# A change to a kernel

A Trainium2 kernel in Tile for eight cores. Each change is traced through the code before it is run; then its result is given, and at the end why.

## The inputs

From the reference program:

~~~python
D_MODEL = 1024
BATCH = 1
SEQ = 1024
DEPTH = 2
CHUNK = 64
N_MIXERS = 2
EPS = 1e-6
GM_BLOCK = 128
GM_HEADS = 8
GM_WIDTH = 2 * D_MODEL
GM_HEAD_DIM = GM_WIDTH // GM_HEADS
HG_EXPAND = 128
HG_HEADS = D_MODEL // HG_EXPAND
HG_KEY = HG_EXPAND
HG_VAL = D_MODEL // HG_HEADS
FFN_HIDDEN = 2816
CONV_WIDTH = 3
N_A = (DEPTH + 1) // 2
N_B = DEPTH // 2
kernel_name = "hybrid_gmlp_hgrn2_convffn_adaln"
_drawn_inputs = setup_float32
def setup_float32(seed: int = 0) -> dict:
    key = jax.random.key(0)
    ks = jax.random.split(key, 20)
    nrm = jax.random.normal
    f32 = jnp.float32
    D, F2 = D_MODEL, 2 * FFN_HIDDEN
    return {
        "x": nrm(ks[0], (BATCH, SEQ, D), f32),
        "c": nrm(ks[1], (BATCH, D), f32),
        "gm_w_in": nrm(ks[2], (N_A, D, 2 * GM_WIDTH), f32) * D ** -0.5,
        "gm_ln_g": 1.0 + 0.02 * nrm(ks[3], (N_A, GM_WIDTH), f32),
        "gm_ln_b": 0.02 * nrm(ks[4], (N_A, GM_WIDTH), f32),
        "gm_w_s": nrm(ks[5], (N_A, GM_HEADS, GM_BLOCK, GM_BLOCK), f32) * GM_BLOCK ** -0.5,
        "gm_b_s": 1.0 + 0.1 * nrm(ks[6], (N_A, GM_HEADS, GM_BLOCK), f32),
        "gm_w_out": nrm(ks[7], (N_A, GM_WIDTH, D), f32) * GM_WIDTH ** -0.5,
        "hg_w_in": nrm(ks[8], (N_B, D, 4 * D), f32) * D ** -0.5,
        "hg_lb": 0.5 * nrm(ks[9], (N_B, D), f32),
        "hg_gn_g": 1.0 + 0.02 * nrm(ks[10], (N_B, D), f32),
        "hg_w_out": nrm(ks[11], (N_B, D, D), f32) * D ** -0.5,
        "ffn_w_up": nrm(ks[12], (DEPTH, D, F2), f32) * D ** -0.5,
        "ffn_conv_w": nrm(ks[13], (DEPTH, CONV_WIDTH, F2), f32) * CONV_WIDTH ** -0.5,
        "ffn_conv_b": 0.02 * nrm(ks[14], (DEPTH, F2), f32),
        "ffn_w_down": nrm(ks[15], (DEPTH, FFN_HIDDEN, D), f32) * FFN_HIDDEN ** -0.5,
        "norm_g": 1.0 + 0.02 * nrm(ks[16], (DEPTH, 2, D), f32),
        "ada_w": nrm(ks[17], (DEPTH, D, 6 * D), f32) * D ** -0.5,
        "ada_b": 0.02 * nrm(ks[18], (DEPTH, 6 * D), f32),
        "final_g": 1.0 + 0.02 * nrm(ks[19], (D,), f32),
    }
def setup_float32(seed=0):
    import zlib
    import numpy as np
    out = dict(_drawn_inputs(seed))
    spreads = {}
    factors = {'gm_ln_g': 17.845,
     'gm_ln_b': 17.808,
     'hg_gn_g': 103.918,
     'ffn_conv_b': 21.807,
     'final_g': 24.319,
     'gm_b_s': 2.735}
    for name, (base, spread) in spreads.items():
        noise = np.random.default_rng([zlib.crc32(name.encode()), seed]).standard_normal(out[name].shape)
        drawn = base * np.exp(spread * noise) if base else spread * noise
        out[name] = __import__('jax').numpy.asarray(drawn.astype(out[name].dtype))
    for name, factor in factors.items():
        out[name] = (out[name] * factor).astype(out[name].dtype)
    return out
def setup_inputs():
    return {k: jnp.asarray(v).astype(jnp.bfloat16) for k, v in setup_float32(0).items()}
~~~

## The kernel

This version passes the check below. Parts that the changes do not touch are left out, as marked.

~~~python
import ml_dtypes
import numpy as np
import concourse.bass as bass
from concourse import mybir
from concourse.libnrt import CoreAddress, logical_to_physical_core_id
from concourse.replica_groups import get_dma_mask_from_physical
AF = mybir.ActivationFunctionType
ALU = mybir.AluOpType
F32 = mybir.dt.float32
BF = mybir.dt.bfloat16
ENG = mybir.EngineType
EPS = 1e-6
P = 128
T = 64
CORES = [list(range(8))]
LEVELS = [64, 32, 16, 8, 4, 2, 1]
LNEXP = "natural_log_exp_and_others"
def input_shard_spec():
    return {}
def _tables():
    t = np.arange(P)
    cum = np.zeros((P, 8, P), np.float32)
    mask = []
    for n, b in enumerate(LEVELS):
        blk = t // (2 * b)
        second = (t % (2 * b)) >= b
        mid = blk * 2 * b + b - 1
        for o in range(P):
            if second[o]:
                cum[:, n, o] = (t > mid[o]) & (t <= o)
            else:
                cum[:, n, o] = (t > o) & (t <= mid[o])
        m = (blk[:, None] == blk[None, :]) & ~second[:, None] & second[None, :]
        if n:
            mask.append(m[:, second].astype(np.float32))
    cum[:, 7, :] = t[:, None] <= t[None, :]
    mask.append(np.eye(P, dtype=np.float32))
    suf = (t[:, None] > t[None, :]).astype(np.float32)
    return np.concatenate(
        [np.eye(P, dtype=np.float32), suf, cum.reshape(P, -1)] + mask, axis=1
    ).astype(ml_dtypes.bfloat16)
def kernel(tc, ins, outs):
    nc = tc.nc
    out = outs[0]
    pid = nc.sync.partition_id()
    pida = nc.scalar.partition_id()
    mm_ = nc.tensor.matmul
    act = nc.scalar.activation
    V = nc.vector
    G = nc.gpsimd
    table = nc.inline_tensor(_tables(), name="own_tables")
    with (
        tc.manual_schedule(engines={ENG.PE, ENG.Activation, ENG.SP, ENG.DVE}),
        tc.sbuf_pool(name="const", bufs=1) as const,
        tc.sbuf_pool(name="wts", bufs=1) as wts,
        tc.sbuf_pool(name="act", bufs=1) as actp,
        tc.psum_pool(name="ps", bufs=1) as ps,
    ):
        def bank(name):
            return ps.tile([P, 512], F32, name=name, tag="mm", bufs=5)
        def bank_bf(name):
            return ps.tile([P, 1024], BF, name=name, tag="mm", bufs=5)
        def bank_acc(name):
            return ps.tile([P, 512], F32, name=name, tag="acc", bufs=3)
        recent = []
        sync_dep = mybir.DependencyInfo(mybir.DependencyClass.Sync, mybir.DependencyReason.DATA)
        def wload(dst, src, depth=3, after=None):
            i = nc.sync.dma_start(out=dst, in_=src)
            if len(recent) >= depth:
                tc.add_manual_dep(i.ins, recent[-depth].ins.name, sync_dep)
            if after is not None:
                tc.add_manual_dep(i.ins, after.ins.name, sync_dep)
            recent.append(i)
            return i
        row = lambda ap, n: ap.rearrange("(r p) -> r p", p=P)
        tabs = const.tile([P, 1792], BF, name="tabs")
        vecA = const.tile([P, P], BF, name="vecA")
        vecB = const.tile([1, P], BF, name="vecB")
        vec2 = const.tile([48, P], BF, name="vec2")
        V.memset(vecA[:], 0.0)
        vecM0 = const.tile([2, P], BF, name="vecM0")
        vecM = const.tile([10, P], BF, name="vecM")
        nc.scalar.dma_start(out=vecA[40:48, :], in_=row(ins["c"][0], 8))
        nc.scalar.dma_start(out=tabs[:, 0:128], in_=table[:, 0:128])
        nc.scalar.dma_start(out=vecA[0:32, :], in_=ins["norm_g"].rearrange("l s (r p) -> (l s r) p", p=P))
        ident = tabs[:, 0:128]
        m_suf = tabs[:, 128:256]
        m_cum = tabs[:, 256:1280].rearrange("p (l t) -> p l t", l=8)
        m_msk = tabs[:, 1280:1792]
        def load_ada(name, l, c0, n):
            t = wts.tile([P, 8, n], BF, name=name, tag="ada0a" if n == 256 else "ada")
            src = ins["ada_w"][l].rearrange("(kt p) c -> p kt c", p=P)
            m = 2 if n == 256 else 4
            def pieces(a, b, depth, after=None):
                for h in range(a, b):
                    k = slice(h * 8 // m, (h + 1) * 8 // m)
                    wload(t[:, k, :], src[:, k, bass.ds(pid * n + c0, n)], depth=depth, after=after)
            return t, pieces
        nc.scalar.dma_start(out=vecM0[:], in_=row(ins["ada_b"][0, bass.ds(pida * 256, 256)], 2))
        ada0a, go = load_ada("ada0a", 0, 0, 256)
        x_tok = const.tile([P, 1024], BF, name="x_tok", tag="two")
        def load_x(h):
            nc.sync.dma_start(out=x_tok[h * T:(h + 1) * T, :], in_=ins["x"][0, bass.ds(pid * T + h * 512, T), :])
        load_x(0)
        go(0, 2, 9)
        load_x(1)
        gm_in = wts.tile([P, 8, 2, 256], BF, name="gm_in", tag="win")
        src_gm = ins["gm_w_in"][0].rearrange("(kt p) (s c) -> p kt s c", p=P, s=2)
        def load_gm(s, after=None):
            for z in range(2):
                wload(gm_in[:, z * 4:z * 4 + 4, s, :], src_gm[:, z * 4:z * 4 + 4, s, bass.ds(pid * 256, 256)], depth=9,
                      after=after)
        load_gm(1)
        nc.sync.dma_start(out=vecM[0:4, :], in_=row(ins["ada_b"][0, bass.ds(pid * 512 + 2048, 512)], 4))
        nc.sync.dma_start(out=vecM[4:10, :], in_=row(ins["ada_b"][1, bass.ds(pid * 768, 768)], 6))
        gm_pool = tc.sbuf_pool(name="gm", bufs=1)
        gm = gm_pool.__enter__()
        ws_n = gm.tile([P, P], BF, name="ws_n")
        lng = gm.tile([P, 256], BF, name="lng")
        lnb = gm.tile([P, 256], BF, name="lnb")
        bs1 = gm.tile([1, P], BF, name="bs1")
        V.memset(vec2[:], 0.0)
        def small_loads():
            gd = nc.sync.dma_start
            gd(out=ws_n[:], in_=ins["gm_w_s"][0, bass.ds(pid, 1)].rearrange("o n m -> n (o m)"))
            gd(out=bs1[:], in_=ins["gm_b_s"][0, bass.ds(pid, 1), :])
            gd(out=lng[:], in_=ins["gm_ln_g"][0:1, bass.ds(pid * 256, 256)].to_broadcast([P, 256]))
            gd(out=lnb[:], in_=ins["gm_ln_b"][0:1, bass.ds(pid * 256, 256)].to_broadcast([P, 256]))
        def late_loads():
            gd = nc.sync.dma_start
            gd(out=vecB[0:1, :], in_=ins["hg_gn_g"][0:1, bass.ds(pid * 128, 128)])
            cw = ins["ffn_conv_w"].rearrange("l j (h c) -> (l j h) c", h=2)
            cb = ins["ffn_conv_b"].rearrange("l (h c) -> (l h) c", h=2)
            for t in range(3):
                sz = 128 if t < 2 else 96
                sl = bass.ds(pid * 352 + t * 128, sz)
                gd(out=vec2[t * 16:t * 16 + 12, :sz], in_=cw[:, sl])
                gd(out=vec2[t * 16 + 12:t * 16 + 16, :sz], in_=cb[:, sl])
        load_gm(0)
        ada0b, ada0b_go = load_ada("ada0b", 0, 2048, 512)
        ada0b_go(0, 2, 9)
        def big(name):
            return wts.tile([P, 8, 1024], BF, name=name, tag="w16", bufs=6)
        def load_kt(name, ap, k0, after=None):
            t = big(name)
            src = ap.rearrange("(kt p) c -> p kt c", p=P)
            for k in range(8):
                wload(t[:, k, :], src[:, k0 + k, :], after=after)
            return t
        def load_up(l, after=None):
            t = wts.tile([P, 8, 2, 352], BF, name=f"up{l}", tag="up")
            src = ins["ffn_w_up"][l].rearrange("(kt p) (h c) -> p kt h c", p=P, h=2)
            for h in range(2):
                for z in range(2):
                    wload(t[:, z * 4:z * 4 + 4, h, :], src[:, z * 4:z * 4 + 4, h, bass.ds(pid * 352, 352)], after=after)
            return t
        def load_down(l, i, after=None):
            src = ins["ffn_w_down"][l].rearrange("(r q) c -> q r c", q=352)
            sz = 128 if i < 2 else 96
            t = big(f"down{l}_{i}")
            for h in range(8):
                wload(t[:sz, h, :], src[i * 128:i * 128 + sz, h, :], after=after)
            return t
        ones = const.tile([P, P], BF, name="ones")
        V.memset(ones[:], 1.0)
        inv_d = const.tile([P, P], BF, name="inv_d")
        V.memset(inv_d[:], 1.0 / 1024)
        inv_h = const.tile([P, P], BF, name="inv_h")
        V.memset(inv_h[:], 1.0 / 128)
        epsc = const.tile([P, 1], F32, name="epsc")
        V.memset(epsc[:], EPS)
        zeros = const.tile([P, 512], BF, name="zeros")
        V.memset(zeros[:], 0.0)
        def warm(n):
            p = bank("warm")
            for _ in range(n):
                mm_(p[:], lhsT=ones[:], rhs=zeros[:], start=True, stop=True)
        mhalf = const.tile([P, 4], F32, name="mhalf")
        V.memset(mhalf[:], -0.5)
        nc.scalar.preload_act_table_set(LNEXP)
        cT = const.tile([P, P], F32, name="cT")
        mT = const.tile([P, 12], F32, name="mT")
        pt = bank_bf("pt_c")
        nc.tensor.transpose(pt[:, 0:P], vecA[:], ident)
        nc.tensor.transpose(pt[:, P:P + 2], vecM0[:], ident[0:2, 0:2])
        cond = const.tile([P, 8], BF, name="cond")
        cs = const.tile([P, 8], F32, name="cs")
        V.tensor_single_scalar(cs[:], pt[:, 40:48], -60.0, op=ALU.max)
        act(cs[:], cs[:], AF.Exp, scale=-1.0)
        act(cs[:], cs[:], AF.Ln, bias=1.0)
        act(cs[:], cs[:], AF.Exp, scale=-1.0)
        V.tensor_copy(out=cT[:, 0:48], in_=pt[:, 0:48])
        V.tensor_copy(out=mT[:, 0:2], in_=pt[:, P:P + 2])
        V.tensor_tensor(out=cond[:], in0=cs[:], in1=cT[:, 40:48], op=ALU.mult)
        xs = []
        def load_tokens(h):
            px = bank_bf(f"px{h}")
            for d in range(8):
                nc.tensor.transpose(px[:, d * T:(d + 1) * T], x_tok[h * T:(h + 1) * T, d * 128:(d + 1) * 128],
                                    ident[h * T:(h + 1) * T, h * T:(h + 1) * T])
            xT = actp.tile([P, 8, T], F32, name=f"xT{h}", tag=f"xT{h}", bufs=2)
            if h == 0:
                V.tensor_copy(out=xT[:].rearrange("p a b -> p (a b)"), in_=px[:, 0:512])
            else:
                act(xT[:].rearrange("p a b -> p (a b)"), px[:, 0:512], AF.Copy)
            xs.append(xT)
        load_tokens(0)
        def late_bias():
            pt = bank_bf("pt_m")
            nc.tensor.transpose(pt[:, 0:10], vecM[:], ident[0:10, 0:10])
            V.tensor_copy(out=mT[:, 2:12], in_=pt[:, 0:10])
        modv = {}
        sent = []
        gsv = {}
        def gains(l, s):
            g = const.tile([P, 8], F32, name=f"gs{l}{s}")
            V.scalar_tensor_tensor(out=g[:], in0=modv[l, 3 * s + 1], scalar=1.0,
                                   in1=cT[:, (l * 2 + s) * 8:(l * 2 + s) * 8 + 8], op0=ALU.add, op1=ALU.mult)
            gsv[l, s] = g
        def modulation(l, w, c0, nt, brow, name):
            pm = bank(f"pm_{name}")
            for j in range(nt):
                for k in range(8):
                    mm_(pm[:, j:j + 1], lhsT=w[:, k, j * 128:(j + 1) * 128], rhs=cond[:, k:k + 1],
                        start=(k == 0), stop=(k == 7))
            mloc = const.tile([P, nt], F32, name=f"ml_{name}")
            V.tensor_tensor(out=mloc[:], in0=pm[:, 0:nt], in1=mT[:, brow:brow + nt], op=ALU.add)
            mall = const.tile([P, 8, nt], F32, name=f"ma_{name}")
            with tc.collective(replica_groups=CORES, shared_outs=[mall[:]], sems=1) as cc:
                (s,) = cc.sems
                n = cc.remote_dma_broadcast_einops(mall[:], mloc[:], remote_sem=s, repeat="R p f -> S p R f")
                sent.append(cc.last_trigger)
                cc.wait_inc(s, n, acquire=[mall[:]])
            m = mall[:].rearrange("p r f -> p (r f)")
            for j in range(nt):
                modv[l, c0 + j] = m[:, j * 8:(j + 1) * 8]
        def bc(v, n=8):
            return v.unsqueeze(2).to_broadcast([P, n, T])
        def sumsq_mm(sq, name):
            ss = bank(f"ss_{name}")
            for d in range(8):
                mm_(ss[:, 0:T], lhsT=inv_d[:], rhs=sq[:, d, :], start=(d == 0), stop=(d == 7))
            return ss
        def rstd_act(ss, h, name):
            ln = actp.tile([P, T], F32, name=f"ln_{name}", tag=f"ln{h}")
            act(ln[:], ss[:, 0:T], AF.Ln, bias=epsc[:])
            rstd = actp.tile([P, T], F32, name=f"rstd_{name}", tag=f"rstd{h}")
            act(rstd[:], ln[:], AF.Exp, scale=-0.5)
            return rstd
        def squares(x, h, name):
            sq = actp.tile([P, 8, T], BF, name=f"sq_{name}", tag=f"sq{h}")
            for q in range(4):
                act(sq[:, 2 * q:2 * q + 2, :], x[:, 2 * q:2 * q + 2, :], AF.Square)
            return sq
        def pool_op(f):
            with tc.issue_after(sent[-1].ins):
                f()
        hps = [[actp.tile([P, 2, 8, T], BF, name=f"hp{h}{g}") for g in range(4)] for h in range(2)]
        def hk(h, k):
            return hps[h][k // 2][:, k % 2]
        def send(cc, h, g, hh, sem):
            n = cc.remote_dma_broadcast_einops(hps[h][g][:], hh[:, 2 * g:2 * g + 2, :], remote_sem=sem,
                                               repeat="R p d f -> S p d R f")
            sent.append(cc.last_trigger)
            cc.wait_inc(sem, n, acquire=[hps[h][g][:]])
        def modulated(h, xg, row, gain, shift, name, emit):
            hh = actp.tile([P, 8, T], BF, name=f"h_{name}", tag=f"h{h}")
            def product(g):
                sl = slice(2 * g, 2 * g + 2)
                by = row[:].unsqueeze(1).to_broadcast([P, 2, T]) if row is not None else bc(gain[:, sl], 2)
                V.tensor_tensor(out=xg[:, sl, :], in0=xg[:, sl, :], in1=by, op=ALU.mult)
            product(0)
            for g in range(4):
                if g < 3:
                    product(g + 1)
                sl = slice(2 * g, 2 * g + 2)
                V.tensor_tensor(out=hh[:, sl, :], in0=xg[:, sl, :], in1=bc(shift[:, sl], 2), op=ALU.add)
                emit(g, hh)
        def norm_start(h, l, s, name, on=lambda f: f(V)):
            sq = squares(xs[h], h, name)
            xg = actp.tile([P, 8, T], F32, name=f"xg_{name}", tag=f"xg{h}")
            on(lambda e: e.tensor_tensor(out=xg[:], in0=xs[h][:], in1=bc(gsv[l, s][:]), op=ALU.mult))
            return sq, xg
        def norm(h, l, s, name, begun=None):
            sq, xg = begun or norm_start(h, l, s, name)
            rstd = rstd_act(sumsq_mm(sq, name), h, name)
            with tc.collective(replica_groups=CORES, shared_outs=[t[:] for t in hps[h]], sems=4) as cc:
                modulated(h, xg, rstd, None, modv[l, 3 * s], name, lambda g, hh: send(cc, h, g, hh, cc.sems[g]))
        def acc_pair(name):
            return [bank_acc(f"{name}{g}") for g in range(2)]
        def residual(h, acc, l, s, name, dt=F32):
            xn = actp.tile([P, 8, T], dt, name=f"x_{name}", tag=f"xT{h}", bufs=2)
            m = modv[l, 3 * s + 2]
            for d in range(8):
                V.scalar_tensor_tensor(out=xn[:, d, :], in0=acc[d // 4][:, (d % 4) * T:(d % 4 + 1) * T],
                                       scalar=m[:, d:d + 1], in1=xs[h][:, d, :], op0=ALU.mult, op1=ALU.add)
            xs[h] = xn
        def proj(acc, w, r, first, last, sz=P, hook=None, at=0):
            order = [(k, d) for g in range(2) for k in range(8) for d in range(4 * g, 4 * g + 4)]
            if last:
                order = [(k, d) for d in range(8) for k in range(8)]
            for n, (k, d) in enumerate(order):
                if hook and n == at:
                    hook()
                mm_(acc[d // 4][:, (d % 4) * T:(d % 4 + 1) * T], lhsT=w[:sz, k, d * 128:(d + 1) * 128], rhs=r(k),
                    start=(first and n in (0, 32)), stop=(last and k == 7), skip_group_check=True)
        modulation(0, ada0a, 0, 2, 0, "0a")
        rst = []
        for h in range(2):
            if h:
                load_tokens(1)
            sq = squares(xs[h], h, f"g{h}")
            warm(2)
            rst.append(rstd_act(sumsq_mm(sq, f"g{h}"), h, f"g{h}"))
        warm(6)
        nc.scalar.preload_act_table(AF.Gelu)
        with tc.collective(replica_groups=CORES, shared_outs=[t[:] for h in range(2) for t in hps[h]], sems=8) as cc:
            for h in range(2):
                xg = actp.tile([P, 8, T], F32, name=f"xg_g{h}", tag=f"xg{h}")
                V.tensor_tensor(out=xg[:], in0=xs[h][:], in1=rst[h][:].unsqueeze(1).to_broadcast([P, 8, T]),
                                op=ALU.mult)
                if h == 0:
                    gains(0, 0)
                modulated(h, xg, None, gsv[0, 0], modv[0, 0], f"g{h}",
                          lambda g, hh: send(cc, h, g, hh, cc.sems[4 * h + g]))
        small_loads()
        late_loads()
        ada0b_go(2, 4, 3, sent[-1])
        wsT = gm.tile([P, P], BF, name="wsT")
        v2T = const.tile([P, 48], F32, name="v2T")
        def setup_gm():
            pw = bank_bf("pw")
            nc.tensor.transpose(pw[:, 0:P], ws_n[:], ident)
            V.tensor_copy(out=wsT[:], in_=pw[:, 0:P])
            V.memset(wsT[64:128, 0:64], 0.0)
        mixb = gm.tile([P, 256], BF, name="mixb")
        def setup_bias():
            pb = bank("pb")
            for j in range(2):
                mm_(pb[:, j * 128:(j + 1) * 128], lhsT=lnb[:, j * 128:(j + 1) * 128], rhs=wsT[:], start=True, stop=False)
                mm_(pb[:, j * 128:(j + 1) * 128], lhsT=ones[0:1, :], rhs=bs1[:], start=False, stop=True)
            V.tensor_copy(out=mixb[:], in_=pb[:, 0:256])
        def setup_rest():
            pt = bank_bf("pt_vec")
            nc.tensor.transpose(pt[:, 0:1], vecB[:], ident[0:1, 0:1])
            V.tensor_copy(out=cT[:, 40:41], in_=pt[:, 0:1])
            pt2 = bank_bf("pt_vec2")
            nc.tensor.transpose(pt2[:, 0:48], vec2[:], ident[0:48, 0:48])
            V.tensor_copy(out=v2T[:], in_=pt2[:, 0:48])
        vvs = [gm.tile([P, 4, 256], F32, name=f"vv{h}") for h in range(2)]
        uTs = [gm.tile([P, 2, 512], BF, name=f"uT{h}") for h in range(2)]
        stalls = [gm.tile([P, 8, 4, 2], F32, name=f"stall{h}") for h in range(2)]
        rts = [gm.tile([P, 8, P], BF, name=f"rt{h}") for h in range(2)]
        def gm_v(h):
            vv = vvs[h]
            st = gm.tile([P, 4, 2], F32, name=f"st{h}")
            bn = gm.tile([P, 4, 6], F32, name=f"bn{h}")
            pv = [bank(f"pv{h}{z}") for z in range(2)]
            order = [(b, k) for g in range(4) for b in range(4) for k in (2 * g, 2 * g + 1)]
            if h:
                order = [(b, k) for b in range(4) for k in range(8)]
            for b, k in order:
                mm_(pv[b // 2][:, (b % 2) * 256:(b % 2 + 1) * 256], lhsT=hk(h, k)[:, 2 * b:2 * b + 2, :],
                    rhs=gm_in[:, k, 1, :], start=(k + b % 2 == 0), stop=(k == 7), skip_group_check=True)
            for z in range(2):
                act(vv[:, 2 * z:2 * z + 2, :].rearrange("p a b -> p (a b)"), pv[z][:], AF.Gelu)
            for b in range(4):
                V.bn_stats(out=bn[:, b, :], in_=vv[:, b, :])
            for b in range(4):
                V.bn_aggr(out=st[:, b, :], in_=bn[:, b, :])
            with tc.collective(replica_groups=CORES, shared_outs=[stalls[h][:]], sems=1) as cc:
                n = cc.remote_dma_broadcast_einops(stalls[h][:].rearrange("p r b t -> p r (b t)"),
                                                   st[:].rearrange("p b t -> p (b t)"),
                                                   remote_sem=cc.sems[0], repeat="R p f -> S p R f")
                sent.append(cc.last_trigger)
                cc.wait_inc(cc.sems[0], n, acquire=[stalls[h][:]])
        def gm_u(h, j):
            pu = bank(f"pu{h}{j}")
            for k in range(8):
                mm_(pu[:], lhsT=gm_in[:, k, 0, j * 128:(j + 1) * 128], rhs=hk(h, k), start=(k == 0), stop=(k == 7))
            act(uTs[h][:, j, :], pu[:], AF.Gelu)
        mixes = [{}, {}]
        def gm_stats(h):
            S = stalls[h][:].rearrange("p r b t -> p b t r")
            acc = gm.tile([P, 4, 2], F32, name=f"sta{h}")
            V.tensor_reduce(out=acc[:], in_=S, op=ALU.add, axis=mybir.AxisListType.X)
            mu = gm.tile([P, 4], F32, name=f"mu{h}")
            V.tensor_single_scalar(mu[:], acc[:, :, 0], 0.125, op=ALU.mult)
            dv = gm.tile([P, 4, 8], F32, name=f"dv{h}")
            V.tensor_tensor(out=dv[:], in0=S[:, :, 0, :], in1=mu[:].unsqueeze(2).to_broadcast([P, 4, 8]),
                            op=ALU.subtract)
            V.tensor_tensor(out=dv[:], in0=dv[:], in1=dv[:], op=ALU.mult)
            d2 = gm.tile([P, 4], F32, name=f"d2{h}")
            V.tensor_reduce(out=d2[:], in_=dv[:], op=ALU.add, axis=mybir.AxisListType.X)
            V.tensor_tensor(out=d2[:], in0=d2[:], in1=acc[:, :, 1], op=ALU.add)
            V.tensor_scalar(out=d2[:], in0=d2[:], scalar1=0.125, scalar2=EPS, op0=ALU.mult, op1=ALU.add)
            rs = gm.tile([P, 4], F32, name=f"rsv{h}")
            pool_op(lambda: G.tensor_tensor(out=rs[:], in0=d2[:], in1=mhalf[:], op=ALU.pow))
            mixes[h].update(mu=mu, rs=rs)
        def gm_centre(h):
            vn = gm.tile([P, 4, 256], BF, name=f"vn{h}")
            for b in range(4):
                V.scalar_tensor_tensor(out=vn[:, b, :], in0=vvs[h][:, b, :], scalar=mixes[h]["mu"][:, b:b + 1],
                                       in1=lng[:], op0=ALU.subtract, op1=ALU.mult)
            mixes[h]["vn"] = vn
        def gm_weights(h):
            w = gm.tile([P, 4, P], BF, name=f"wsr{h}")
            V.tensor_tensor(out=w[:], in0=wsT[:].unsqueeze(1).to_broadcast([P, 4, P]),
                            in1=mixes[h]["rs"][:].unsqueeze(2).to_broadcast([P, 4, P]), op=ALU.mult)
            mixes[h]["w"] = w
        def gm_mix(h):
            vn, w = mixes[h]["vn"], mixes[h]["w"]
            gT = gm.tile([P, 8, 2, T], BF, name=f"gT{h}")
            for j in range(2):
                pS = bank(f"pS{h}{j}")
                mm_(pS[:], lhsT=ident, rhs=mixb[:, j * 128:(j + 1) * 128].unsqueeze(1).to_broadcast([P, 4, P]),
                    start=True, stop=False, skip_group_check=True)
                for b in range(4):
                    mm_(pS[:, b * 128:(b + 1) * 128], lhsT=vn[:, b, j * 128:(j + 1) * 128], rhs=w[:, b, :],
                        start=False, stop=(b == 3), skip_group_check=True)
                V.tensor_tensor(out=gT[:, :, j, :], in0=pS[:].rearrange("p (s t) -> p s t", t=T),
                                in1=uTs[h][:, j, :].rearrange("p (s t) -> p s t", t=T), op=ALU.mult)
            with tc.collective(replica_groups=CORES, shared_outs=[rts[h][:]], sems=1) as cc:
                n = cc.remote_dma_broadcast_einops(rts[h][:], gT[:].rearrange("p s j t -> p s (j t)"),
                                                   remote_sem=cc.sems[0], rearrange="R p S f -> S p R f")
                sent.append(cc.last_trigger)
                cc.wait_inc(cc.sems[0], n, acquire=[rts[h][:]])
        def gm_out(h, part, acc, hook=None, at=0):
            r = rts[h][:].rearrange("p r (j t) -> p (r j) t", j=2)
            proj(acc, w_out[part], lambda k: r[:, part * 8 + k, :], part == 0, part == 1, hook=hook, at=at)
        gm_v(0)
        setup_gm()
        gm_v(1)
        w_out = [load_kt(f"w_out{c}", ins["gm_w_out"][0], c * 8, after=sent[3]) for c in range(2)]
        up0 = load_up(0)
        ada1, ada1_go = load_ada("ada1", 1, 0, 768)
# ... lines 437 to 457 left out
        residual(0, acA, 0, 0, "r0A")
        nc.scalar.preload_act_table_set(LNEXP)
        acB = acc_pair("acB_gm")
        gm_out(1, 0, acB, hook=lambda: norm(0, 0, 1, "f0A"), at=40)
# ... lines 462 to 467 left out
        def up_mm(l, up, h, i, idle=0, hook=None):
            sz = 128 if i < 2 else 96
            pz = [bank(f"z{l}{h}{i}{s}") for s in range(2)]
            for _ in range(idle):
                mm_(pz[0][:], lhsT=ones[:], rhs=zeros[:], start=True, stop=True)
            order = [(s, k) for s in range(2) for k in range(8)]
            if i == 0:
                order = [(s, k) for k in range(8) for s in range(2)]
            for n, (s, k) in enumerate(order):
                if hook and n == 8:
                    hook()
                mm_(pz[s][:sz, :], lhsT=up[:, k, s, i * 128:i * 128 + sz], rhs=hk(h, k), start=(k == 0), stop=(k == 7))
            return pz
        def up_tile(l, up, h, i, s, hook=None, at=3):
            sz = 128 if i < 2 else 96
            p = bank(f"z{l}{h}{i}{s}")
            for k in range(8):
                if hook and k == at:
                    hook()
                mm_(p[:sz, :], lhsT=up[:, k, s, i * 128:i * 128 + sz], rhs=hk(h, k), start=(k == 0), stop=(k == 7))
            return p
        early[0, 0] = up_mm(0, up0, 0, 0)
        halo = const.tile([P, 6, 2], F32, name="halo")
        edge = const.tile([P, 6, 2], F32, name="edge")
        V.memset(halo[:], 0.0)
        v2 = v2T[:].rearrange("p (i c) -> p i c", c=16)
        def edges(l):
            taps = [v2[:, :, l * 6 + 2 * j:l * 6 + 2 * j + 2].unsqueeze(3) for j in range(2)]
            e, f = (t[:].rearrange("p (i s) t -> p i s t", s=2) for t in (edge, halo))
            V.tensor_tensor(out=e, in0=f, in1=taps[0].to_broadcast([P, 3, 2, 2]), op=ALU.mult)
            V.tensor_tensor(out=f[..., 0:1], in0=f[..., 1:2], in1=taps[1], op=ALU.mult)
            V.tensor_tensor(out=e[..., 0:1], in0=e[..., 0:1], in1=f[..., 0:1], op=ALU.add)
        def conv_start(l, h, i, pz, cv):
# ... lines 501 to 507 left out
            def tap(n):
                for s, a in enumerate(pz):
                    V.scalar_tensor_tensor(out=ts[s][:sz, n:], in0=a[:sz, :512 - n], scalar=w[s][2 - n],
                                           in1=ts[s][:sz, n:], op0=ALU.mult, op1=ALU.add)
                    if h == 0 and n == 2:
                        V.tensor_copy(out=halo[:sz, i * 2 + s, :], in_=a[:sz, 510:512])
                    if h == 1 and n == 2:
                        V.tensor_tensor(out=ts[s][:sz, 0:2], in0=ts[s][:sz, 0:2], in1=edge[:sz, i * 2 + s, :],
                                        op=ALU.add)
                return ts
            tap(1)
            return lambda: tap(2)
        def conv(l, h, i, pz, cv):
            return conv_start(l, h, i, pz, cv)()
        def ffn(l, up, start_loads, gate, mid, after, join):
            with tc.sbuf_pool(name=f"ffn{l}", bufs=1) as fp:
                rT = [[fp.tile([P, 8, T], BF, name=f"rT{h}{i}") for i in range(3)] for h in range(2)]
                def cv(name):
                    return fp.tile([P, 512], F32, name=name, tag="cv", bufs=4)
                def up_half(h, pre={}):
                    with tc.collective(replica_groups=CORES, shared_outs=[t[:] for t in rT[h]], sems=3) as cc:
                        for i in range(3):
                            sz = 128 if i < 2 else 96
                            tg, tv = pre[i] if i in pre else conv(l, h, i, early.pop((h, i), None) or up_mm(l, up, h, i), cv)
                            ge = fp.tile([P, 512], BF, name=f"ge{h}{i}", tag="ge", bufs=2)
                            act(ge[:sz], tg[:sz], AF.Gelu)
                            g = fp.tile([P, 8, T], BF, name=f"gg{h}{i}", tag="gg", bufs=4)
                            mul = lambda e: e.tensor_tensor(out=g[:sz].rearrange("p a b -> p (a b)"), in0=ge[:sz],
                                                            in1=tv[:sz], op=ALU.mult)
                            if i < 2:
                                pool_op(lambda: mul(G))
# ... lines 539 to 551 left out
                if l == 0:
                    gains(1, 0)
                    gains(1, 1)
                nc.scalar.preload_act_table_set(LNEXP)
                def down_part(h, i, acc, hook=None, at=0):
                    sz = 128 if i < 2 else 96
                    proj(acc, loads[i], lambda k: rT[h][i][:sz, k, :], i == 0, i == 2, sz, hook, at)
# ... lines 559 to 568 left out
        hg_in = wts.tile([P, 8, 4, 128], BF, name="hg_in", tag="win")
        spare = []
        def loads0(go):
            r = [load_down(0, i, after=go) for i in range(3)]
            spare.append(r[1])
            wload(tabs[:, 128:1792], table[:, 128:1792])
            src = ins["hg_w_in"][0].rearrange("(kt p) (s c) -> p kt s c", p=P, s=4)
            for s in (1, 2, 0, 3):
                wload(hg_in[:, :, s, :], src[:, :, s, bass.ds(pid * 128, 128)])
            return r
        def mid0():
            modulation(1, ada1, 0, 6, 6, "1")
        def tok_major(h, s, make=bank):
            p = make(f"pt{h}{s}")
            for g in range(4):
                for b in range(4):
                    for k in (2 * g, 2 * g + 1):
                        mm_(p[:, b * 128:(b + 1) * 128], lhsT=hk(h, k)[:, 2 * b:2 * b + 2, :], rhs=hg_in[:, k, s, :],
                            start=(k + b == 0), stop=(k == 7), skip_group_check=True)
            return p
        abs_ = {}
        def gate_floor(h, pf, pool, tag):
            abs_[h] = pool.tile([P, 512], F32, name=f"ab{h}", tag=tag)
            V.tensor_single_scalar(abs_[h][:], pf[:], -60.0, op=ALU.max)
        def early_f():
            gate_floor(0, tok_major(0, 1), wts, "ada0a")
        def to_hg(h):
            begun = norm_start(h, 1, 0, f"hg{h}")
            if h:
                early_f()
            norm(h, 1, 0, f"hg{h}", begun)
        def to_f0(cv):
            ts = conv(0, 0, 0, early.pop((0, 0)), cv)
            norm(1, 0, 1, "f0B", begun)
            return {0: ts}
        ffn(0, up0, loads0, sent[-3], mid0, to_hg, to_f0)
        with tc.sbuf_pool(name="hg", bufs=1) as hg:
            def flat(ap):
                return ap.rearrange("p a b -> p (a b)")
            def pair(name, shape, dt=BF, bufs=2):
                return [hg.tile(shape, dt, name=f"{name}{h}", tag=name, bufs=bufs) for h in range(2)]
# ... lines 610 to 613 left out
            kq = [hg.tile([P, 1024], BF, name=f"kq{h}") for h in range(2)]
            kT = [t[:, 0:512] for t in kq]
            qs = [t[:, 512:1024] for t in kq]
            E = [wts.tile([P, 8, 512], BF, name="EA", tag="ada"), hg.tile([P, 8, 512], BF, name="EB")]
            stb = pair("stb", [P, 4, P])
            ro = pair("ro", [P, 8, T])
            st = wts.tile([P, 8, P], F32, name="st", tag="ada0a")
            def feat_major(h, s, make=bank, hook=None, at=3):
                p = make(f"pqg{h}{s}")
                for k in range(8):
                    if hook and k == at:
                        hook()
                    mm_(p[:], lhsT=hg_in[:, k, s, :], rhs=hk(h, k), start=(k == 0), stop=(k == 7))
                return p
            def gates(h):
                ab = abs_[h]
                act(ab[:], ab[:], AF.Exp, scale=-1.0)
                act(flat(lf[h][:]), ab[:], AF.Ln, bias=1.0)
                act(ab[:], flat(lf[h][:]), AF.Exp, scale=-1.0)
            def keys(h):
                V.tensor_scalar(out=flat(kt[h][:]), in0=abs_[h][:], scalar1=-1.0, scalar2=1.0, op0=ALU.mult,
                                op1=ALU.add)
            def floor(p, dst):
                V.tensor_single_scalar(dst, p[:], -60.0, op=ALU.max)
            def sigmoid(h, s, dst):
                e = const.tile([P, 512], F32, name=f"sg{h}{s}", tag="two")
                act(e[:], dst, AF.Exp, scale=-1.0)
                act(e[:], e[:], AF.Ln, bias=1.0)
                r = hg.tile([P, 512], BF, name=f"sgb{h}{s}", tag="sgb", bufs=2)
                act(r[:], e[:], AF.Exp, scale=-1.0)
                return r
            def expo_mm(h, c):
                pe = [bank(f"pe{h}{c}{g}") for g in range(2)]
                for g in range(2):
                    mm_(pe[g][:], lhsT=lf[h][:, c, :], rhs=m_cum[:, g * 4:g * 4 + 4, :], start=True, stop=True)
                def rest(gs=range(2)):
                    for g in gs:
                        act(E[h][:, g * 4:g * 4 + 4, c * 128:(c + 1) * 128],
                            pe[g][:].rearrange("p (l t) -> p l t", l=4), AF.Exp, scale=-1.0)
                return rest
            def expo(h, c):
                expo_mm(h, c)()
            dec = [hg.tile([P, 4], F32, name=f"dec{h}") for h in range(2)]
            khat = {}
            def transp(h):
                pk = ps.tile([P, 1024], BF, name=f"pk{h}", tag="mm" if h else "acc", bufs=5 if h else 3)
                for c in range(4):
                    nc.tensor.transpose(pk[:, c * 128:(c + 1) * 128], kt[h][:, c, :], ident)
                V.tensor_copy(out=kT[h], in_=pk[:, 0:512])
            def decays(h):
                psf = bank(f"psf{h}")
                mm_(psf[:], lhsT=m_suf, rhs=lf[h][:], start=True, stop=True)
                ptot = bank(f"ptot{h}")
                for c in range(4):
                    mm_(ptot[:, c:c + 1], lhsT=lf[h][:, c, :], rhs=ones[:, 0:1], start=True, stop=True)
                kh = khat[h] = hg.tile([P, 4, P], BF, name=f"khat{h}", tag="khat")
                act(flat(kh[:]), psf[:], AF.Exp, scale=-1.0)
                act(dec[h][:], ptot[:, 0:4], AF.Exp, scale=-1.0)
                pool_op(lambda: G.tensor_tensor(out=kh[:], in0=kh[:], in1=kt[h][:], op=ALU.mult))
            def states_mm(h):
                pkv = (bank if h else bank_acc)(f"pkv{h}")
                for c in range(4 - h):
                    mm_(pkv[:, c * 128:(c + 1) * 128], lhsT=khat[h][:, c, :], rhs=vt[h][:, c, :],
                        start=True, stop=True)
                return pkv
            def advance(h, c, pkv):
                n = h * 4 + c
                src = pkv[:, c * 128:(c + 1) * 128]
                if n == 0:
                    V.tensor_copy(out=st[:, 1, :], in_=src)
                elif n < 7:
                    V.scalar_tensor_tensor(out=st[:, n + 1, :], in0=st[:, n, :], scalar=dec[h][:, c:c + 1],
                                           in1=src, op0=ALU.mult, op1=ALU.add)
                if c == 2:
                    c0 = 1 - h
                    pool_op(lambda: G.tensor_copy(out=stb[h][:, c0:, :], in_=st[:, h * 4 + c0:h * 4 + 4, :]))
            def halves(ap, b):
                return ap.rearrange("p (n two b) -> p n two b", two=2, b=b)
            def scale(h, z, a=0, b=7):
                ts = slice(z * 256, (z + 1) * 256)
                f = kq[h][:, z * 256:z * 256 + 1]
                for n in range(a, b):
                    w = LEVELS[n]
                    e = E[h][:, n, ts].rearrange("p (n two b) -> p n two b", two=2, b=w)
                    v = bass.AP(f.tensor, f.offset, [f.ap[0], (2 * w, 128 // w), (512 + w, 2), (1, w)])
                    V.tensor_tensor(out=e, in0=e, in1=v, op=ALU.mult)
                if b == 7:
                    pool_op(lambda: G.tensor_tensor(out=E[h][:, 7, ts], in0=E[h][:, 7, ts], in1=qs[h][:, ts], op=ALU.mult))
            def top(h, make, idle=0):
                pl = make(f"pl{h}")
                for _ in range(idle):
                    mm_(pl[:], lhsT=ones[:], rhs=zeros[:], start=True, stop=True)
                for c in range(4):
                    o = c * 128
                    mm_(pl[0:T, c * T:(c + 1) * T], lhsT=E[h][:, 0, o:o + T], rhs=E[h][:, 0, o + T:o + 128],
                        start=True, stop=True)
                w = hg.tile([T, 4, T], BF, name=f"w64{h}", tag="w64")
                act(flat(w[:]), pl[0:T, 0:4 * T], AF.Copy)
                return w
            def scores_mm(h, c, make=bank):
                cs = slice(c * 128, (c + 1) * 128)
                pc = make(f"pc{h}{c}")
                for n, b in enumerate(LEVELS):
                    if n:
                        mm_(pc[:, (n - 1) * T:n * T], lhsT=E[h][:, n, cs], rhs=halves(E[h][:, n, cs], b)[:, :, 1, :],
                            start=True, stop=True)
                mm_(pc[:, 384:512], lhsT=kT[h][:, cs], rhs=qs[h][:, cs], start=True, stop=True)
                return pc
            def scores(h, c, pc):
                W = hg.tile([P, 512], BF, name=f"W{h}{c}", tag="W", bufs=4)
                V.tensor_tensor(out=W[:], in0=pc[:], in1=m_msk, op=ALU.mult)
                return W
            def outs_mm(h, c, W, w64, po):
                o = po[:, c * 128:(c + 1) * 128]
                mm_(o, lhsT=vt[h][:, c, :], rhs=W[:, 384:512], start=(c == 0), stop=False, skip_group_check=True)
                mm_(o[:, T:], lhsT=vt[h][0:T, c, :], rhs=w64[:, c, :], start=False, stop=False, skip_group_check=True)
                for n, b in enumerate(LEVELS):
                    if n:
                        mm_(halves(o, b)[:, :, 1, :], lhsT=vt[h][:, c, :], rhs=W[:, (n - 1) * T:n * T],
                            start=False, stop=(n == 6 and h + c == 0), skip_group_check=True)
            def carry_mm(h, po):
                for c in range(1 - h, 4):
                    mm_(po[:, c * 128:(c + 1) * 128], lhsT=stb[h][:, c, :], rhs=E[h][:, 7, c * 128:(c + 1) * 128],
                        start=False, stop=True, skip_group_check=True)
            def gnorm(h, po):
                sq = hg.tile([P, 512], BF, name=f"sqo{h}", tag="khat")
                act(sq[:], po[:], AF.Square)
                def rest():
                    pss = bank(f"pss{h}")
                    mm_(pss[:], lhsT=inv_h[:], rhs=sq[:], start=True, stop=True)
                    og = hg.tile([P, 8, T], BF, name=f"og{h}", tag="kt", bufs=2)
                    V.scalar_tensor_tensor(out=flat(og[:]), in0=po[:], scalar=cT[:, 40:41], in1=gsil[h][:],
                                           op0=ALU.mult, op1=ALU.mult)
                    rs = hg.tile([P, 512], F32, name=f"rs{h}", tag="rs")
                    act(rs[:], pss[:], AF.Ln, bias=epsc[:])
                    act(rs[:], rs[:], AF.Exp, scale=-0.5)
                    V.tensor_tensor(out=flat(og[:]), in0=flat(og[:]), in1=rs[:], op=ALU.mult)
                    with tc.collective(replica_groups=CORES, shared_outs=[ro[h][:]], sems=1) as cc:
                        n = cc.remote_dma_broadcast_einops(ro[h][:], og[:], remote_sem=cc.sems[0],
# ... lines 753 to 756 left out
            go = sent[-5]
            hg_out = load_kt("hg_out", ins["hg_w_out"][0], 0, after=go)
            up1 = load_up(1)
            down1 = [big(f"down1_{i}") for i in range(3)]
            def load_down1(a, b, after=None):
                src = ins["ffn_w_down"][1].rearrange("(r q) c -> q r c", q=352)
                for n in range(a, b):
                    i, h = divmod(n, 8)
                    sz = 128 if i < 2 else 96
                    wload(down1[i][:sz, h, :], src[i * 128:i * 128 + sz, h, :], after=after)
            load_down1(0, 4)
            def silu(dst, r, e):
                e.tensor_tensor(out=dst, in0=dst, in1=r[:], op=ALU.mult)
            def values(h):
                p = tok_major(h, 2, bank_acc)
                def rest():
                    if h:
                        act(flat(vt[h][:]), p[:], AF.Copy)
                    else:
                        V.tensor_copy(out=flat(vt[h][:]), in_=p[:])
                return rest
# ... lines 778 to 843 left out
            def late_scores():
                w64.append(top(1, bank))
                pcs = [scores_mm(1, 2, bank_acc), scores_mm(1, 3)]
                Ws.extend(scores(1, 2 + c, pcs[c]) for c in range(2))
                pkv = states_mm(1)
                for c in range(3):
                    advance(1, c, pkv)
# ... lines 851 to 853 left out
            cvs = wts.tile([P, 4, 512], F32, name="cvs", tag="ada")
# ... lines 855 to 867 left out
        def to_f1(cv):
            residual(1, acB, 1, 0, "rhB")
            begun = norm_start(1, 1, 1, "f1B")
            early[0, 2] = [up_tile(1, up1, 0, 2, 0, lambda: norm(1, 1, 1, "f1B", begun), 5)]
            early[0, 2].append(up_tile(1, up1, 0, 2, 1))
            pre[1] = tap()
            return pre
        fin_pool = tc.sbuf_pool(name="fin", bufs=1)
        fin = fin_pool.__enter__()
        grow = fin.tile([T, 1024], BF, name="grow")
        nc.sync.dma_start(out=grow[:], in_=ins["final_g"][:].unsqueeze(0).to_broadcast([T, 1024]))
        def final_start(h, pt):
            x = xs[h]
            sq = squares(x, h, f"fin{h}")
            pss = bank(f"ss_fin{h}")
            for d in range(8):
                nc.tensor.transpose(pt[0:T, d * 128:(d + 1) * 128], x[:, d, :], ident)
            for d in range(8):
                mm_(pss[0:T, 0:1], lhsT=sq[:, d, :], rhs=inv_d[:, 0:1], start=(d == 0), stop=(d == 7))
            rstd = fin.tile([T, 2], F32, name=f"rstd_fin{h}")
            act(rstd[:, 0:1], pss[0:T, 0:1], AF.Ln, bias=epsc[0:T])
            act(rstd[:, 1:2], rstd[:, 0:1], AF.Exp, scale=-0.5)
            return rstd
        to_root = []
        def final_send(h, pt, rstd):
            y = fin.tile([T, 1024], BF, name=f"y{h}")
# ... lines 894 to 900 left out
            for g in range(4):
                V.scalar_tensor_tensor(out=y[:, sl[g]], in0=pt[0:T, sl[g]], scalar=rstd[:, 1:2], in1=grow[:, sl[g]],
                                       op0=ALU.mult, op1=ALU.mult)
            for arm in tc.SwitchCoreId([ENG.Pool]):
                rank = arm.logical % 8
# ... lines 906 to 916 left out
        def final(h):
            pt = bank_bf(f"py{h}")
            final_send(h, pt, final_start(h, pt))
        ffn(1, up1, lambda go: down1, None, lambda: None, final, to_f1)
        to_root[0].__exit__(None, None, None)
        fin_pool.__exit__(None, None, None)
~~~

## The check

Each version is built for the chip and then run in the instruction-level simulator with its race detector on. The run must end, and the outputs must be finite and agree with the reference within bounds. A version can fail by a data race, a semaphore race, a deadlock, NaN or inf, wrong values, a read of memory that it has not written, or a refusal by the build. The simulator fills memory that was never written with NaN and refuses most reads of bytes that still belong to an earlier tile. Tile gives a tile its slot at its first write; tiles of one tag take their slots in the order in which the code first writes them, while other ready work may be reordered; a deadlock over slots is found when the kernel is built.

## Change 1, to the kernel above

~~~diff
--- before.py
+++ after.py
@@ -74,14 +74,15 @@
             return i
         row = lambda ap, n: ap.rearrange("(r p) -> r p", p=P)
         tabs = const.tile([P, 1792], BF, name="tabs")
-        vecA = const.tile([P, P], BF, name="vecA")
+        vecA = const.tile([72, P], BF, name="vecA")
+        vecM0 = vecA[32:34, :]
+        vecC = vecA[64:72, :]
         vecB = const.tile([1, P], BF, name="vecB")
         vec2 = const.tile([48, P], BF, name="vec2")
-        V.memset(vecA[:], 0.0)
-        vecM0 = const.tile([2, P], BF, name="vecM0")
         vecM = const.tile([10, P], BF, name="vecM")
-        nc.scalar.dma_start(out=vecA[40:48, :], in_=row(ins["c"][0], 8))
+        nc.scalar.dma_start(out=vecC, in_=row(ins["c"][0], 8))
         nc.scalar.dma_start(out=tabs[:, 0:128], in_=table[:, 0:128])
+        nc.scalar.preload_act_table_set(LNEXP)
         nc.scalar.dma_start(out=vecA[0:32, :], in_=ins["norm_g"].rearrange("l s (r p) -> (l s r) p", p=P))
         ident = tabs[:, 0:128]
         m_suf = tabs[:, 128:256]
@@ -96,7 +97,7 @@
                     k = slice(h * 8 // m, (h + 1) * 8 // m)
                     wload(t[:, k, :], src[:, k, bass.ds(pid * n + c0, n)], depth=depth, after=after)
             return t, pieces
-        nc.scalar.dma_start(out=vecM0[:], in_=row(ins["ada_b"][0, bass.ds(pida * 256, 256)], 2))
+        nc.scalar.dma_start(out=vecM0, in_=row(ins["ada_b"][0, bass.ds(pida * 256, 256)], 2))
         ada0a, go = load_ada("ada0a", 0, 0, 256)
         x_tok = const.tile([P, 1024], BF, name="x_tok", tag="two")
         def load_x(h):
@@ -177,21 +178,18 @@
                 mm_(p[:], lhsT=ones[:], rhs=zeros[:], start=True, stop=True)
         mhalf = const.tile([P, 4], F32, name="mhalf")
         V.memset(mhalf[:], -0.5)
-        nc.scalar.preload_act_table_set(LNEXP)
         cT = const.tile([P, P], F32, name="cT")
         mT = const.tile([P, 12], F32, name="mT")
+        warm(8)
         pt = bank_bf("pt_c")
-        nc.tensor.transpose(pt[:, 0:P], vecA[:], ident)
-        nc.tensor.transpose(pt[:, P:P + 2], vecM0[:], ident[0:2, 0:2])
+        nc.tensor.transpose(pt[:, 0:8], vecC, ident[64:72, 64:72])
         cond = const.tile([P, 8], BF, name="cond")
         cs = const.tile([P, 8], F32, name="cs")
-        V.tensor_single_scalar(cs[:], pt[:, 40:48], -60.0, op=ALU.max)
+        V.tensor_single_scalar(cs[:], pt[:, 0:8], -60.0, op=ALU.max)
+        V.tensor_copy(out=cT[:, 48:56], in_=pt[:, 0:8])
         act(cs[:], cs[:], AF.Exp, scale=-1.0)
         act(cs[:], cs[:], AF.Ln, bias=1.0)
         act(cs[:], cs[:], AF.Exp, scale=-1.0)
-        V.tensor_copy(out=cT[:, 0:48], in_=pt[:, 0:48])
-        V.tensor_copy(out=mT[:, 0:2], in_=pt[:, P:P + 2])
-        V.tensor_tensor(out=cond[:], in0=cs[:], in1=cT[:, 40:48], op=ALU.mult)
         xs = []
         def load_tokens(h):
             px = bank_bf(f"px{h}")
@@ -205,6 +203,12 @@
                 act(xT[:].rearrange("p a b -> p (a b)"), px[:, 0:512], AF.Copy)
             xs.append(xT)
         load_tokens(0)
+        V.tensor_tensor(out=cond[:], in0=cs[:], in1=cT[:, 48:56], op=ALU.mult)
+        pt = bank_bf("pt_n")
+        nc.tensor.transpose(pt[:, 0:2], vecM0, ident[32:34, 32:34])
+        nc.tensor.transpose(pt[:, 2:34], vecA[0:32, :], ident[0:32, 0:32])
+        V.tensor_copy(out=mT[:, 0:2], in_=pt[:, 0:2])
+        V.tensor_copy(out=cT[:, 0:32], in_=pt[:, 2:34])
         def late_bias():
             pt = bank_bf("pt_m")
             nc.tensor.transpose(pt[:, 0:10], vecM[:], ident[0:10, 0:10])
@@ -312,7 +316,7 @@
             sq = squares(xs[h], h, f"g{h}")
             warm(2)
             rst.append(rstd_act(sumsq_mm(sq, f"g{h}"), h, f"g{h}"))
-        warm(6)
+        warm(4)
         nc.scalar.preload_act_table(AF.Gelu)
         with tc.collective(replica_groups=CORES, shared_outs=[t[:] for h in range(2) for t in hps[h]], sems=8) as cc:
             for h in range(2):
@@ -357,8 +361,6 @@
             bn = gm.tile([P, 4, 6], F32, name=f"bn{h}")
             pv = [bank(f"pv{h}{z}") for z in range(2)]
             order = [(b, k) for g in range(4) for b in range(4) for k in (2 * g, 2 * g + 1)]
-            if h:
-                order = [(b, k) for b in range(4) for k in range(8)]
             for b, k in order:
                 mm_(pv[b // 2][:, (b % 2) * 256:(b % 2 + 1) * 256], lhsT=hk(h, k)[:, 2 * b:2 * b + 2, :],
                     rhs=gm_in[:, k, 1, :], start=(k + b % 2 == 0), stop=(k == 7), skip_group_check=True)
~~~

### Trace

1. The diff by hunk.
 - Hunk 1: `vecA` shrinks from `[P, P]` to `[72, P]`; `vecM0` becomes `vecA[32:34, :]` and `vecC` is `vecA[64:72, :]`. The old `vecM0` tile and `V.memset(vecA[:], 0.0)` go. `c` loads into `vecC`, and `preload_act_table_set(LNEXP)` moves up between two DMAs of the Activation queue.
 - Hunk 2: the bias DMA writes `vecM0`, now a view.
 - Hunk 3: the old preload goes, `warm(8)` is added, `pt_c` holds only the `c` transpose in columns 0:8, `cT[:, 48:56]` receives `c`, and three V operations leave.
 - Hunk 4: after `load_tokens(0)` come the `cond` product, a new bank `pt_n` of tag "mm" with two transposes into columns 0:2 and 2:34, and copies into `mT` and `cT[:, 0:32]`.
 - Hunk 5: `warm(6)` becomes `warm(4)`.
 - Hunk 6: `gm_v(1)` takes the interleaved order of `gm_v(0)`.

2. Without the memset, is any unwritten byte of `vecA` read? The DMAs write rows 0:32 (`norm_g`: 2·2·8 = 32 rows), 32:34 (256 values, two rows) and 64:72 (eight rows). The readers are `vecC` (64:72), `vecM0` (32:34) and `vecA[0:32, :]`. Rows 34:64 have no reader. The three row sets are disjoint, and each reader matches its writer exactly, so the NaN question is answered by these lines.

3. Operand legality of the transposes. `vecC` and `ident[64:72, 64:72]` both start at partition 64; `vecM0` and `ident[32:34, 32:34]` at 32; `vecA[0:32, :]` and `ident[0:32, 0:32]` at 0. All are permitted PE row starts, and each diagonal block of the identity is itself an identity, loaded by `tabs[:, 0:128]`. Contractions are 8, 2 and 32; the outputs are 128×8, 128×2 and 128×32. In bf16, columns 2:34 start at byte 4 with an even count of 32, so each two-element word is aligned. Shapes and alignment hold.

4. Does a name keep its old meaning? `cond` formerly read `cT[:, 40:48]`; it now reads `cT[:, 48:56]`, written by `V.tensor_copy(out=cT[:, 48:56], in_=pt[:, 0:8])` earlier on V. `cT` is 128 columns wide. `setup_rest` later writes column 40, which nothing else now uses. `gains` reads at most columns 0:32, filled from `pt[:, 2:34]`. `modulation(0, ada0a, ...)` comes after both copies, and its `mT[:, 0:2]` comes from `pt[:, 0:2]`. Rebinding `pt` follows the `pt_c` reads in program text. Values agree with the old layout.

5. Could the new order of V and PE wait in a circle? PE order is warm(8), the `c` transpose, eight `x_tok` transposes, the two in `pt_n`, then `modulation`. V order is max, copy of `c`, copy of `xT0`, the product, the two copies. The product needs the three `act` calls on `cs`, which need the max, which needs `pt_c`. The `xT0` copy needs `px0` and the sync-queue load of `x`. None needs a later item. `warm` uses `ones` and `zeros`, memset above it. Tag "mm" has five slots: `warm`, `pt_c`, `px0`, `pt_n`, `pm_0a` are first written in that order; later takers find the `warm` slot released after its last matmul. No cycle appears.

6. Moving the preload: the next `act` is the `Exp` on `cs`, in the same set. No activation of another set stands between on the printed lines; the first `AF.Gelu` preload comes after the norms.

7. `gm_v(1)` by hand. Trips: (b0,k0), (b0,k1), (b1,k0), (b1,k1), (b2,k0)... A middle trip is (b2,k4); the last is (b3,k7). `start=(k + b % 2 == 0)` is true at (b0,k0) for `pv[0]` and at (b2,k0) for `pv[1]`, each the first write into its bank. (b1,k0) at columns 256:512 finds clear bits and overwrites; later trips add. No second start clears an open group. Each trip reads `hk(1, k)`, gated by the arrivals declared for `hps[1][g]`. The sum per output still covers k = 0..7.

8. Row tiles. The two consecutive PE instructions in `pt_n` are `nc.tensor.transpose(pt[:, 0:2], vecM0, ident[32:34, 32:34])` and `nc.tensor.transpose(pt[:, 2:34], vecA[0:32, :], ident[0:32, 0:32])`. The first occupies array rows from 32 with K=2, one 32-row strip; the second rows 0:32 with K=32, the other strip. Both write all 128 partitions of one 2 KiB bank, at bytes 0:4 and 4:68. Is anything ordering them? Both sit on PE and no copy lies between them, so only queue order holds.

9. Does queue order suffice? The Trainium skill's PSUM page states that different row tiles may not access one bank at the same time, that software must keep them apart, and that two TensorE writes from different row tiles of one tiling mode into one bank × quadrant raise `PSUM_COLLISION`. Its TensorE page says matmuls in distinct row groups run concurrently, starts about 4 ns apart. Issue order therefore does not separate these two writes. Tile orders two TensorE instructions in one bank by the queue alone, and its account excepts exactly row tiles. The bank conflict stands open.

10. Was this already in the kernel? Earlier, `vecA[:]` used all 128 rows and `vecM0[:]` rows from 0, so their row groups overlapped and the second could not run beside the first. `px0` and `px1` each take one row half into their own banks. `outs_mm` mixes K=128 with rows 0:64, overlapping. The new `pt_c` transpose at row 64 and `px0` at rows 0:64 are disjoint tiles but in different banks. Only `pt_n` pairs disjoint row tiles in one bank.

11. `warm(4)` only drops two writes to a bank nobody reads. The const pool loses the separate `vecM0` tile's bytes. Partly left-out bodies such as `up_mm` and `conv_start` are not touched by the diff.

12. Weighing: reads, values, slots and legality close by steps 2 to 7. The remaining fault is the pair of transposes in `pt_n` from row strips 32 and 0 into one bank, with no wait between them. It is met early, before the first modulation. The uncertainty is whether the race detector treats such short same-queue transposes as concurrent. The forecast is a PSUM bank conflict, reported as a data race.

Verdict before the run: it fails with a data race (chance of passing: 30 in 100).

### Result

The version failed with a data race.

~~~text
concourse.bass_interp.WorkerRaceCondition: Worker process crashed during simulation: 1 (exit code 1), 2 (exit code 1), 3 (exit code 1), 4 (exit code 1), 5 (exit code 1), 6 (exit code 1), 7 (exit code 1), 8 (exit code 1)
Worker 1 raised bass_rust.PsumBankConflict: PSUM bank conflict (core 0): PE WRITE(pt_n_190) and the earlier PE WRITE(pt_n_190) both use PSUM bank 2, partitions 0-31, and nothing orders them: the earlier instruction is PE instruction #36 and engine PE is only synchronized with PE instructions through #0. PSUM collision: two Tensor Engine matmuls from different row tiles (stationary operands at SBUF partitions 32 and 0, tiling mode 32x128) write the same PSUM bank quadrant (partitions 0-127 and 0-127) without ordering. The PE array runs different row tiles of one tiling mode concurrently; on trn [cut]
Prior Instruction I-191 :  PE Matmult out=[dt.bfloat16@pt_n_190_set:[[1024, 128], [1, 2]]] in=[dt.bfloat16@tabs_112_set+57376:[[1792, 2], [1, 2]], dt.bfloat16@vecA_113_set+4096:[[128, 2], [1, 128]]] start_tensor_calc=True stop_tensor_calc=True is_transpose=True tile_size=(32, 128) tile_position=(32, 0) ldweights=False  layer=timed_kernel
Current Instruction I-192 :  PE Matmult out=[dt.bfloat16@pt_n_190_set+2:[[1024, 128], [1, 32]]] in=[dt.bfloat16@tabs_112_set:[[1792, 32], [1, 32]], dt.bfloat16@vecA_113_set:[[128, 32], [1, 128]]] start_tensor_calc=True stop_tensor_calc=True is_transpose=True tile_size=(32, 128) tile_position=(0, 0) ldweights=False  update:S[PE_88]+=2 layer=timed_kernel
Prior Instruction Traceback:
File "kernel.py", line 208, in kernel
nc.tensor.transpose(pt[:, 0:2], vecM0, ident[32:34, 32:34])
~~~

## Trying a fix

Steps 8 to 10 found it: I-191 at tile_position (32, 0) and I-192 at (0, 0), both tile_size (32, 128), write `pt_n` in bank 2 unordered. One transpose of the adjacent rows `vecA[0:34, :]` supplies a single row tile and needs no extra bank; no other printed pair repeats the slip.

~~~diff
--- before.py
+++ after.py
@@ -206,8 +206,7 @@
         V.tensor_tensor(out=cond[:], in0=cs[:], in1=cT[:, 48:56], op=ALU.mult)
         pt = bank_bf("pt_n")
-        nc.tensor.transpose(pt[:, 0:2], vecM0, ident[32:34, 32:34])
-        nc.tensor.transpose(pt[:, 2:34], vecA[0:32, :], ident[0:32, 0:32])
-        V.tensor_copy(out=mT[:, 0:2], in_=pt[:, 0:2])
-        V.tensor_copy(out=cT[:, 0:32], in_=pt[:, 2:34])
+        nc.tensor.transpose(pt[:, 0:34], vecA[0:34, :], ident[0:34, 0:34])
+        V.tensor_copy(out=mT[:, 0:2], in_=pt[:, 32:34])
+        V.tensor_copy(out=cT[:, 0:32], in_=pt[:, 0:32])
         def late_bias():
             pt = bank_bf("pt_m")
~~~

With one instruction writing `pt_n`, no second row tile exists in that bank. All 34 rows are written by the two DMAs, the output is 34 aligned bf16 columns, and both copies take the moved columns. The slot count stays at five up to `pm_0a`. The new risk is a contraction of 34 rows, which starts legally at partition 0. A later fault in the reordered `gm_v(1)` could still have been hidden, but its waits match those of `gm_v(0)`. Chance of passing: 87 in 100.

The patched version passed the check.

The run confirms that with one transpose into `pt_n` the whole version passes, the interleaved `gm_v(1)` included; no run tested that hunk alone, and the patched version was not run on a chip. The patch cures the fault, since no second row tile writes the bank. It gives up one small independence: the bias transpose now waits for the `norm_g` load too. The printed code shows no other place to mend.

## Why change 1 failed

The Trainium skill's PSUM page gives the rule: different row tiles of one tiling mode may not write one bank × quadrant unordered, and disjoint columns do not help. Before the change, the pair in `pt_c` had overlapping row groups, which protected it. The failing version would likely go wrong on a chip too (not run): the page measured error 1004 or silently wrong sums for two such TensorE writes of one tiling mode.

The trace in hindsight. The forecast was right by the right cause, and steps 8 and 9 decided it. One aside in step 4 is false: column 40, "which nothing else now uses", is read by `gnorm` as `scalar=cT[:, 40:41]`; that is the value `setup_rest` puts there, so no harm follows. Step 11 also errs in calling `up_mm` partly left out: its body is printed whole, and of the two it names only `conv_start` has lines left out; the diff touches neither, so its conclusion stands. The result settles the doubt of step 12: the detector does treat two short transposes on one queue as concurrent. Apart from that aside and the two transposes that the patch replaced, the pass of the patched version bears out steps 2 to 7 on reads, values, slots and legality as far as the check reaches. The deciding steps, 8 and 9, rested on no left-out lines.

To carry over. When matmuls or transposes of one tiling mode take their operands from disjoint row groups, whether these lie in one SBUF tile or in several, check whether they write the same PSUM bank × quadrant with nothing but the PE queue between them, because queue order does not separate those writes.
